# A change to a kernel

A Trainium2 kernel in raw Bass for eight cores. Each change is traced through the code before it is run; then its result is given, and at the end why.

## The reference

~~~python
import jax, jax.numpy as jnp
from jax import lax
import numpy as np
D_MODEL = 1024
BATCH = 16
SEQ = 2048
DEPTH = 2
DEC_BATCH = 8
DEC_SEQ = 64
PAST_LEN = 4096
CHUNK = 64
W_A = D_MODEL
W_B = D_MODEL
W_C = D_MODEL
CONV_A = 3
CONV_B = 31
MLP_CHUNK = 128
C_GROUPS = 8
C_GROUP_DIM = W_C // C_GROUPS
N_BRANCH = 3
EPS = 1e-6
SPLITS = [W_A, W_A, W_A, W_A, 2 * W_B, W_B, W_C, W_C, W_C, D_MODEL, D_MODEL, D_MODEL]
PROJ_DIM = sum(SPLITS)
SPLIT_IDX = [int(i) for i in np.cumsum(SPLITS)[:-1]]
kernel_name = "parallel_conv_gmlp_stream_step"
def rmsnorm(x, g):
    xf = x.astype(jnp.float32)
    y = xf * lax.rsqrt(jnp.mean(xf * xf, axis=-1, keepdims=True) + EPS)
    return (y * g.astype(jnp.float32)).astype(x.dtype)
def layernorm(x, g, b):
    xf = x.astype(jnp.float32)
    mu = jnp.mean(xf, axis=-1, keepdims=True)
    xc = xf - mu
    y = xc * lax.rsqrt(jnp.mean(xc * xc, axis=-1, keepdims=True) + EPS)
    return (y * g.astype(jnp.float32) + b.astype(jnp.float32)).astype(x.dtype)
def causal_dwconv(prev, x, w):
    xp = jnp.concatenate([prev.astype(x.dtype), x], axis=1)
    y = lax.conv_general_dilated(
        xp, w[:, None, :].astype(x.dtype), window_strides=(1,), padding="VALID",
        dimension_numbers=("NWC", "WIO", "NWC"), feature_group_count=x.shape[-1])
    return y, xp[:, -(w.shape[0] - 1):]
def chunk_spatial_mix(v, w_s, b_s):
    bn, t, _ = v.shape
    pad = (-t) % MLP_CHUNK
    vp = jnp.pad(v, ((0, 0), (0, pad), (0, 0)))
    n = (t + pad) // MLP_CHUNK
    vp = vp.reshape(bn, n, MLP_CHUNK, C_GROUPS, C_GROUP_DIM)
    mask = jnp.tril(jnp.ones((MLP_CHUNK, MLP_CHUNK), dtype=bool))
    wm = jnp.where(mask, w_s, jnp.zeros_like(w_s)).astype(v.dtype)
    s = jnp.einsum("gpq,bnqgc->bnpgc", wm, vp) + b_s.T[:, :, None].astype(v.dtype)
    return s.reshape(bn, n * MLP_CHUNK, W_C)[:, :t]
def mixer_layer(x, prev_a, prev_b, norm_g, w_in, conv_a_w, conv_b_w, conv_b_b,
                ln_b_g, ln_b_b, ln_c_g, ln_c_b, w_s, b_s, gate_b, w_branch, w_out):
    h = rmsnorm(x, norm_g)
    proj = jnp.einsum("btd,de->bte", h, w_in.astype(h.dtype))
    (a_b, a_c, a_x, a_z, b_in, b_z, c_u, c_v, c_z, g_a, g_b, g_c) = jnp.split(proj, SPLIT_IDX, axis=-1)
    conv_a_out, new_a = causal_dwconv(prev_a, a_c * a_x, conv_a_w)
    y_a = a_b * conv_a_out * jax.nn.silu(a_z)
    glu = b_in[..., :W_B] * jax.nn.sigmoid(b_in[..., W_B:])
    conv_b_out, new_b = causal_dwconv(prev_b, glu, conv_b_w)
    y_b = jax.nn.silu(layernorm(conv_b_out + conv_b_b.astype(x.dtype), ln_b_g, ln_b_b)) * jax.nn.silu(b_z)
    u = jax.nn.gelu(c_u)
    v = layernorm(jax.nn.gelu(c_v), ln_c_g, ln_c_b)
    y_c = u * chunk_spatial_mix(v, w_s, b_s) * jax.nn.silu(c_z)
    gb = gate_b.astype(x.dtype)
    m = (jax.nn.sigmoid(g_a + gb[0]) * (y_a @ w_branch[0].astype(x.dtype))
         + jax.nn.sigmoid(g_b + gb[1]) * (y_b @ w_branch[1].astype(x.dtype))
         + jax.nn.sigmoid(g_c + gb[2]) * (y_c @ w_branch[2].astype(x.dtype)))
    x = x + m @ w_out.astype(x.dtype)
    return x, new_a, new_b, v
def setup_inputs(seed: int = 0) -> dict:
    key = jax.random.key(seed)
    ks = jax.random.split(key, 20)
    nrm = lambda k, s: jax.random.normal(k, s, jnp.float32)
    return {
        "x_prompt": nrm(ks[0], (BATCH, SEQ, D_MODEL)),
        "x_sample": nrm(ks[1], (DEC_BATCH, DEC_SEQ, D_MODEL)),
        "cache_conv_a": nrm(ks[2], (DEPTH, DEC_BATCH, CONV_A - 1, W_A)),
        "cache_conv_b": nrm(ks[3], (DEPTH, DEC_BATCH, CONV_B - 1, W_B)),
        "norm_g": 1.0 + 0.05 * nrm(ks[4], (DEPTH, D_MODEL)),
        "w_in": nrm(ks[5], (DEPTH, D_MODEL, PROJ_DIM)) * D_MODEL ** -0.5,
        "conv_a_w": nrm(ks[6], (DEPTH, CONV_A, W_A)) * CONV_A ** -0.5,
        "conv_b_w": nrm(ks[7], (DEPTH, CONV_B, W_B)) * CONV_B ** -0.5,
        "conv_b_b": 0.02 * nrm(ks[8], (DEPTH, W_B)),
        "ln_b_g": 1.0 + 0.05 * nrm(ks[9], (DEPTH, W_B)),
        "ln_b_b": 0.02 * nrm(ks[10], (DEPTH, W_B)),
        "ln_c_g": 1.0 + 0.05 * nrm(ks[11], (DEPTH, W_C)),
        "ln_c_b": 0.02 * nrm(ks[12], (DEPTH, W_C)),
        "w_s": nrm(ks[13], (DEPTH, C_GROUPS, MLP_CHUNK, MLP_CHUNK)) * MLP_CHUNK ** -0.5,
        "b_s": 1.0 + 0.1 * nrm(ks[14], (DEPTH, C_GROUPS, MLP_CHUNK)),
        "gate_b": 0.02 * nrm(ks[15], (DEPTH, N_BRANCH, D_MODEL)),
        "w_branch": nrm(ks[16], (DEPTH, N_BRANCH, W_A, D_MODEL)) * W_A ** -0.5,
        "w_out": nrm(ks[17], (DEPTH, D_MODEL, D_MODEL)) * D_MODEL ** -0.5,
        "final_g": 1.0 + 0.05 * nrm(ks[18], (D_MODEL,)),
    }
def reference(x_prompt, x_sample, cache_conv_a, cache_conv_b, norm_g, w_in, conv_a_w, conv_b_w,
              conv_b_b, ln_b_g, ln_b_b, ln_c_g, ln_c_b, w_s, b_s, gate_b, w_branch, w_out, final_g):
    xp = x_prompt
    pa_list, pb_list = [], []
    for l in range(DEPTH):
        zero_a = jnp.zeros((xp.shape[0], CONV_A - 1, W_A), xp.dtype)
        zero_b = jnp.zeros((xp.shape[0], CONV_B - 1, W_B), xp.dtype)
        xp, na, nb, _ = mixer_layer(xp, zero_a, zero_b, norm_g[l], w_in[l], conv_a_w[l], conv_b_w[l],
                                    conv_b_b[l], ln_b_g[l], ln_b_b[l], ln_c_g[l], ln_c_b[l], w_s[l],
                                    b_s[l], gate_b[l], w_branch[l], w_out[l])
        pa_list.append(na)
        pb_list.append(nb)
    y_prompt = rmsnorm(xp, final_g)
    xs = x_sample
    sa_list, sb_list, sv_list = [], [], []
    for l in range(DEPTH):
        xs, na, nb, v = mixer_layer(xs, cache_conv_a[l], cache_conv_b[l], norm_g[l], w_in[l], conv_a_w[l],
                                    conv_b_w[l], conv_b_b[l], ln_b_g[l], ln_b_b[l], ln_c_g[l], ln_c_b[l],
                                    w_s[l], b_s[l], gate_b[l], w_branch[l], w_out[l])
        sa_list.append(na)
        sb_list.append(nb)
        sv_list.append(v)
    y_sample = rmsnorm(xs, final_g)
    new_conv_a_prompt = jnp.stack(pa_list, axis=0)
    new_conv_b_prompt = jnp.stack(pb_list, axis=0)
    new_conv_a_sample = jnp.stack(sa_list, axis=0)
    new_conv_b_sample = jnp.stack(sb_list, axis=0)
    new_chunk_v_sample = jnp.stack(sv_list, axis=0)
    return (y_prompt, y_sample, new_conv_a_prompt, new_conv_b_prompt, new_conv_a_sample, new_conv_b_sample, new_chunk_v_sample)
~~~

## The kernel

This version passes the check below. Parts that the changes do not touch are left out, as marked.

~~~python
import numpy as np
from contextlib import ExitStack
import concourse.bass as bass
import concourse.mybir as mybir
from concourse.bass_utils import run_bass_kernel_spmd
F32 = mybir.dt.float32
BF16 = mybir.dt.bfloat16
AF = mybir.ActivationFunctionType
ALU = mybir.AluOpType
D = 1024
DEPTH = 2
EPS = 1e-6
# ... lines 13 to 15 left out
NSLOT = 4
NTMP = 10
NPROD = 4
NBLK = 34
R_CBB, R_LBG, R_LBB, R_CA, R_NG, R_FG = 0, 1, 2, 3, 6, 7
R_HALF = 8
R_GB, R_LCG, R_CB = 8, 11, 12
NROW = 12 + KB
SPLIT = 15
class Sched:
    ENG = ("pe", "act", "dve", "pool", "sp")
    def __init__(self):
        self.streams = {e: [] for e in self.ENG}
        self.count = {e: 0 for e in self.ENG}
        self.known = {e: {} for e in self.ENG}
        self.last_w = {}
        self.readers = {}
        self.lane_n = {}
        self.free = {e: 0.0 for e in self.ENG}
        self.fin = {}
# ... lines 36 to 41 stand in the diff
        for r in reads:
            w = self.last_w.get(r)
            if w is not None:
                t = max(t, self.fin[(w[0], w[1])])
        for r in writes:
            w = self.last_w.get(r)
            if w is not None:
                t = max(t, self.fin[(w[0], w[1])])
            for key, (val, src) in self.readers.get(r, {}).items():
                t = max(t, self.fin[(key, val)])
        return t
    def op(self, eng, fn, reads=(), writes=(), lane=None, cost=0.1, pipe=0.0):
# ... lines 54 to 60 stand in the diff
        def add(tok):
            if tok is None:
                return
            key, val, src = tok
            if src is not None and src == eng and not is_dma and eng == "pe":
                return
            if deps.get(key, 0) < val:
                deps[key] = val
# ... lines 69 to 86 left out
        for key, val in deps.items():
# ... lines 88 to 90 left out
        self.free[eng] = start + cost
# ... lines 92 to 98 left out
        for key, val in deps.items():
            if kn.get(key, 0) < val:
                kn[key] = val
                waits.append((key, val))
# ... lines 103 to 109 left out
        self.streams[eng].append((waits, fn, inc))
        return tok
    def barrier(self):
# ... lines 113 to 118 left out
        for e in self.ENG:
            waits = []
            kn = self.known[e]
            for key, val in allk.items():
                if key == e and e == "pe":
                    continue
                if kn.get(key, 0) < val:
                    kn[key] = val
                    waits.append((key, val))
            if waits:
                self.streams[e].append((waits, None, None))
# ... lines 130 to 132 left out
    def get(self):
        assert self.q, "none left"
        return self.q.pop(0)
    def put(self, i):
        assert i not in self.q
        self.q.append(i)
# ... lines 139 to 156 left out
def build_program(n_seq, seq_len, samp_len=64):
# ... lines 158 to 160 left out
    def din(name, shape):
        return nc.dram_tensor(name, list(shape), F32, kind="ExternalInput").ap()
    def dout(name, shape):
        return nc.dram_tensor(name, list(shape), F32, kind="ExternalOutput").ap()
    xin = din("xin", (ntok * D,))
    wblk = din("wblk", (DEPTH, NBLK, 128, 4096))
# ... lines 167 to 179 left out
    wall = nc.dram_tensor("wall", [DEPTH, NBLK, 128, 4096], BF16, kind="Internal").ap()
    x1 = nc.dram_tensor("x1", [ntok * D], F32, kind="Internal").ap()
    S = Sched()
    es = ExitStack()
    with es:
# ... lines 185 to 187 left out
        wring = sb("wring", (128, NSLOT, 4096), BF16)
        ya = sb("ya", (128, 8, 512), BF16)
        yb = sb("yb", (128, 8, 512), BF16)
        yc = sb("yc", (128, 8, 512), BF16)
        v_t = sb("v_t", (128, 4, D), BF16)
        mT = sb("mT", (128, 8, 512), BF16)
        co = sb("co", (128, 8, 512), F32)
        gluT = sb("gluT", (128, 8, HB + 512), BF16)
        xn = sb("xn", (128, 8, 512), F32)
        xr = sb("xr", (128, 4096), F32)
        pacc = sb("pacc", (128, 2, 512), F32)
        tmp_t = sb("tmp_t", (128, NTMP, 512), F32)
        prod = sb("prod", (128, NPROD, 512), F32)
# ... lines 201 to 205 left out
        par = sb("par_t", (128, DEPTH, 8, NROW), F32)
# ... lines 207 to 211 left out
        st = sb("st", (128, 64), F32)
# ... lines 213 to 216 left out
        gv = xr[:, :].rearrange("p (s n) -> p s n", s=4)
        xb = xr[:, :].rearrange("p (c n) -> p c n", c=8)
        banks = Free(8)
        tmps = Free(NTMP)
        def B(b, n, rows=128):
            return ps[0:rows, b * 512:b * 512 + n]
        def PB(b):
            return (("ps", b),)
        def TM(t):
            return (("tmp", t),)
# ... lines 227 to 233 left out
        def ACT(out, in_, func, reads, writes, **kw):
            c = 0.055 + 0.000833 * width(out)
            if "scale" in kw or "bias" in kw:
                c += 0.12
            if "accum_out" in kw:
                c += 0.2
            want = SETS.get(func)
            if func == AF.Tanh and tset[0] not in ("g", "s"):
                want = "g"
            if want is not None and want != tset[0]:
                c += 1.29
                tset[0] = want
            S.op("act", lambda e: e.activation(out=out, in_=in_, func=func, **kw), reads=reads, writes=writes, cost=c)
# ... lines 247 to 250 left out
        def TT(out, in0, in1, op, reads, writes, eng="dve"):
            S.op(eng, lambda e: e.tensor_tensor(out=out, in0=in0, in1=in1, op=op), reads=reads, writes=writes,
                 cost=ecost(eng, out, False))
        def STT(out, in0, scalar, in1, op0, op1, reads, writes):
            S.op("dve", lambda e: e.scalar_tensor_tensor(out=out, in0=in0, scalar=scalar, in1=in1, op0=op0, op1=op1),
                 reads=reads, writes=writes, cost=ecost("dve", out, not isinstance(scalar, float)))
        def TS(out, in0, s1, op0, reads, writes, s2=None, op1=None, eng="dve"):
# ... lines 258 to 264 left out
        def COPY(out, in_, reads, writes, eng="dve"):
            S.op(eng, lambda e: e.tensor_copy(out=out, in_=in_), reads=reads, writes=writes, cost=0.15)
        def DMA(out, in_, reads, writes, lane, eng="sp", pipe=0.75):
            if eng != "sp":
                lane = eng + "_" + lane
            S.op(eng, lambda e: e.dma_start(out=out, in_=in_), reads=reads, writes=writes, lane=lane, cost=0.6, pipe=pipe)
        def PE(fn, reads, writes, cost, more=False):
# ... lines 272 to 276 left out
        def pcol(l, c, r):
            return par[:, l, c, r:r + 1]
        now = [0]
# ... lines 280 to 282 left out
        def later(n, fn):
            dseq[0] += 1
            dues.append((now[0] + n, dseq[0], fn))
# ... lines 286 to 295 left out
        class Chain:
# ... lines 297 to 308 left out
            def ready(self):
# ... lines 310 to 312 left out
                eng, reads, writes = c
# ... lines 314 to 318 left out
            def finish(self):
                while not self.done:
                    if callable(self.cond) and not self.cond():
                        ok = False
                        for ch in list(chains):
                            if ch is not self and not ch.done and (not callable(ch.cond) or ch.cond()):
                                ch.step()
                                ok = True
                                break
                        assert ok, self.name
                        continue
                    self.step()
                if self in chains:
                    chains.remove(self)
        def advance():
            for ch in list(chains):
                n = 0
                while n < 4 and not ch.done and ch.ready():
                    ch.step()
                    n += 1
                if ch.done:
# ... lines 340 to 345 stand in the diff
            S.infill = False
# ... lines 347 to 352 stand in the diff
            while dues:
                now[0] += 1
                run_due()
        plan = []
        ring = dict(next=0, use=0)
        live = set()
        slot_of = {}
        W_PHASE = {"B1": 0, "V": 4, "M": 6, "UZ": 18, "O": 22, "A": 24, "B2": 32}
        def blk_id(key):
            return W_PHASE[key[0]] + key[1]
        def emit_load(n):
            idx, l, key = plan[n]
            b = blk_id(key)
            s = n % NSLOT
# ... lines 367 to 378 stand in the diff
            n = ring["use"]
            assert plan[n][0] == idx and plan[n][2] == key, (plan[n], idx, key)
            live.add(n)
            while ring["next"] <= n:
                assert ring["next"] - NSLOT not in live
# ... lines 384 to 389 stand in the diff
            live.discard(slot_of[(idx, key)])
            ring_pump()
        def wtile(s, t, kk):
            return wring[:, s, (t * 8 + kk) * 128:(t * 8 + kk + 1) * 128]
        def proj(s, t, b, NT, rhs, reads):
            def f(e):
                ins = None
                for kk in range(8):
                    ins = e.matmul(B(b, NT), lhsT=wtile(s, t, kk), rhs=rhs(kk), start=(kk == 0), stop=(kk == 7))
                return ins
            PE(f, tuple(reads) + (("w", s),), PB(b), 8 * NT * 0.000422)
# ... lines 401 to 404 left out
        def hproj(it, s, t, b):
            h = H(it)
            NT = it["NT"]
            proj(s, t, b, NT, lambda kk: hT[:, h, kk, 0:NT], hread(it))
        def xview(ap, it):
            c0, NT = it["col"], it["NT"]
# ... lines 411 to 416 left out
        lock = [False]
        def free_lock():
            return not lock[0]
        def hi_lo(src, res, NT, k, eng):
            yield ("act", res, (("hl", k, 0),))
# ... lines 422 to 431 stand in the diff
                else:
                    t = tmps.get()
                    ACT(tmp_t[:, t, 0:NT], xt[:, c, 0:NT], AF.Square, ((xname, c),), TM(t))
                    yield (eng, TM(t), ())
                    TT(tmp_t[:, acc, 0:NT], tmp_t[:, acc, 0:NT], tmp_t[:, t, 0:NT], ALU.add, TM(acc) + TM(t), TM(acc),
# ... lines 437 to 451 left out
            ACT(B(b, NT), B(b, NT), AF.Ln, PB(b) + ("epsc",), PB(b), bias=epsc[:, 0:1])
            ACT(B(b, NT), B(b, NT), AF.Exp, PB(b), PB(b), scale=-0.5)
        def load_x(dst, dname, src, res, it):
            v = xview(src, it)
            NT = it["NT"]
            for c in range(8):
# ... lines 458 to 467 stand in the diff
            yield ok
            for c in range(8):
                yield ("dve", (("xn", c),) + PB(b), (("hT", h, c),))
# ... lines 471 to 477 stand in the diff
            l, NT = it["l"], it["NT"]
# ... lines 479 to 488 stand in the diff
            for c in range(8):
                yield ("dve", PB(b), ())
                STT(xb[:, c, 0:NT], xb[:, c, 0:NT], pcol(l, c, R_FG), B(b, NT), ALU.mult, ALU.mult,
                    (("xr", c), "par") + PB(b), (("xr", c),))
                yield ("sp", (("xr", c),), ())
                DMA(v[:, c, :], xb[:, c, 0:NT], (("xr", c),), (("yo", it["t"], c),), "xs%d" % c)
            banks.put(b)
# ... lines 496 to 499 left out
        def lnb(it):
            l, W = it["l"], it["cw"]
            e = "pool"
            prev = None
            for n in range(8):
# ... lines 505 to 513 left out
                if n == 1:
                    j0, t0 = prev
# ... lines 516 to 552 left out
            for j in range(8):
                yield ("act", (("co", j),), ())
                ACT(co[:, j, 0:W], co[:, j, 0:W], AF.Silu, (("co", j), "par"), (("co", j),), scale=pcol(l, j, R_LBG),
                    bias=pcol(l, j, R_LBB))
# ... lines 557 to 559 left out
        def dve_chain(it, chs, split):
            l, W = it["l"], it["cw"]
            bk = [banks.get() for _ in chs]
            for ci, (j, ks) in enumerate(chs):
                k = ks[0]
                kw = dict(bias=pcol(l, j, R_CBB)) if k == 0 else {}
                ACT(B(bk[ci], W), glu_in(j, k, W), AF.Identity if k == 0 else AF.Copy, (("glu", j), "par"), PB(bk[ci]),
                    scale=pcol(l, j, R_CB + k), **kw)
            n = max(len(c[1]) for c in chs)
            for i in range(1, n):
                for ci, (j, ks) in enumerate(chs):
                    if i >= len(ks):
                        continue
# ... lines 573 to 588 stand in the diff
            for j, ks in chs:
                it["fin"].append(j)
        forced = [False]
        def fill_dve():
            while dq:
                job = dq[0]
                if "gen" not in job:
                    if len(banks.q) < len(job["chs"]) + (0 if forced[0] else 3):
                        return False
# ... lines 598 to 603 stand in the diff
                    job["cond"] = next(job["gen"])
                except StopIteration:
                    dq.pop(0)
                return True
            return False
        pq = []
        pp = [0]
        def pool_job(it, chs):
            steps = []
            for i in range(max(len(c[1]) for c in chs)):
                for ci, (j, ks) in enumerate(chs):
# ... lines 615 to 621 stand in the diff
                it = job["it"]
# ... lines 623 to 635 stand in the diff
                return True
            return False
        def fill_pool():
            while pq:
                job = pq[0]
                it = job["it"]
                W = it["cw"]
# ... lines 643 to 645 left out
                ci, j, k, i, last = job["steps"][job["a"]]
                if i == 0:
                    if job["a"] < job["p"]:
                        job["a"] += 1
                        continue
                    return False
                if job["a"] not in job["fly"]:
# ... lines 653 to 658 stand in the diff
                out, ores = (co[:, j, 0:W], (("co", j),)) if full else (acc, ares)
                TT(out, acc, prod[:, p, 0:W], ALU.add, ares + (("prod", p),), ores, eng="pool")
                if full:
                    it["fin"].append(j)
                elif last:
                    it["part"] = True
# ... lines 665 to 670 left out
        def conv_finish(it):
            n = 0
            S.infill = True
            forced[0] = True
            while dq or pq:
                a = fill_act()
                b = fill_pool()
                c = fill_dve()
                n += c + b
                assert a or b or c or not (dq or pq), (dq, pq, len(banks.q))
            S.infill = False
            forced[0] = False
            return n
# ... lines 684 to 703 left out
        def ph_B1(it, prev):
            l, idx, NT = it["l"], it["n"], it["NT"]
# ... lines 706 to 760 left out
        def ph_V(it):
            l, idx, NT, h = it["l"], it["n"], it["NT"], H(it)
            chunks = []
# ... lines 764 to 768 left out
            S0, S1, E2, MM, RR, NM = 0, 4, 8, 12, 16, 20
            SR = tuple(("st", q) for q in range(6))
            for s, (c0, rows, kind) in enumerate(chunks):
                for hf in range(2):
                    b = banks.get()
                    def f(e, b=b, hf=hf, c0=c0, rows=rows):
                        ins = None
                        for kk in range(8):
                            ins = e.matmul(B(b, 512, rows), lhsT=hT[:, h, kk, c0:c0 + rows],
                                           rhs=wring[:, sV[hf], kk * 512:(kk + 1) * 512], start=(kk == 0), stop=(kk == 7))
                        return ins
                    PE(f, hread(it) + (("w", sV[hf]),), PB(b), 8 * 512 * 0.000422)
                    ACT(gv[0:rows, s, hf * 512:(hf + 1) * 512], B(b, 512, rows), AF.Gelu_apprx_tanh, PB(b),
# ... lines 782 to 801 stand in the diff
                ACT(v_t[0:rows, s, :], gv[0:rows, s, :], AF.Identity, g + (SR[4], SR[5]), (("v", s),), scale=sc, bias=bi)
                if kind == "s":
                    gb = mT[:, :, :].rearrange("p c n -> p (c n)").bitcast(F32).rearrange("p (a n) -> p a n", a=2)
                    mr = tuple(("m", j) for j in range(8))
                    DMA(gb[0:rows, 0, :], lcg_in[l].partition_broadcast(rows), (), mr, "gb")
                    DMA(gb[0:rows, 1, :], lcb_in[l].partition_broadcast(rows), (), mr, "gb")
                    ACT(gv[0:rows, s, :], gv[0:rows, s, :], AF.Identity, g + (SR[4], SR[5]), g, scale=sc, bias=bi)
# ... lines 809 to 864 stand in the diff
            s = wload(idx, ("O", half))
            for t in range(4):
                d = half * 4 + t
                b = banks.get()
                proj(s, t, b, NT, lambda kk: mT[:, kk, 0:NT], tuple(("m", c) for c in range(8)))
                if t == 3:
                    wdone(idx, ("O", half))
# ... lines 872 to 877 stand in the diff
            l, NT = it["l"], it["NT"]
            bs = banks.get()
            def f(e):
                ins = None
                n = len(it["chunks"])
                for s, (c0, rows, kind) in enumerate(it["chunks"]):
# ... lines 884 to 904 left out
        def ph_UZ(it, q, pend):
            idx, NT = it["n"], it["NT"]
            s = wload(idx, ("UZ", q))
            for jj in range(2):
# ... lines 909 to 919 left out
                tt = tmps.get()
# ... lines 921 to 1030 left out
        def prep_ws(l):
# ... lines 1032 to 1045 left out
            S.op("pool", lambda e: e.affine_select(out=wv, in_=wv, pattern=[[0, 8], [1, 128]], compare_op=ALU.is_ge,
                                                   fill=0.0, base=0, channel_multiplier=-1), reads=rw, writes=rw, cost=1.1)
            yield ("dve", rw, ())
            COPY(wsT[:, l].rearrange("p g q -> p (g q)"), wl, rw, (("wsT", l),))
            for hf in range(2):
# ... lines 1051 to 1062 left out
                yield ("dve", PB(b), ())
                o = bias_sm[:, l, hf * 4:hf * 4 + 4, :].rearrange("p g q -> p (g q)")
                TT(o, B(b, 512), bb[:, hf * 512:(hf + 1) * 512], ALU.add, PB(b) + rb, (("bsm", l),))
                TS(o, o, 0.5, ALU.mult, (("bsm", l),), (("bsm", l),))
                banks.put(b)
        items = []
# ... lines 1069 to 1075 stand in the diff
                plan.append((i["n"], i["l"], k))
        for n, it in enumerate(items):
            pv = items[n - 1] if n else None
            addp(it, *[("B1", q) for q in range(4)], ("V", 0), ("V", 1))
            if pv is not None:
                addp(pv, ("B2", 0), ("B2", 1), *[("M", q) for q in range(12)])
            addp(it, ("UZ", 0))
# ... lines 1083 to 1089 stand in the diff
        S.op("pool", lambda e: e.memset(ones[:], 1.0 / 1024.0), writes=("ones",))
        S.op("pool", lambda e: e.memset(epsc[:], EPS), writes=("epsc",))
        S.op("pool", lambda e: e.memset(mhalf[:], -0.5), writes=("mhalf",))
        S.op("pool", lambda e: e.memset(st[:], 0.0), writes=tuple(("st", q) for q in range(6)))
# ... lines 1094 to 1100 stand in the diff
        for _ in range(3):
            cp.step()
        ring_pump()
        hv = par[:, :, :, R_HALF:NROW].rearrange("p l c r -> p (l c) r")
        TS(hv, hv, 0.5, ALU.mult, ("par",), ("par",))
        for _ in g0:
            pass
        def drive(gen):
            for _ in gen:
                tick()
# ... lines 1111 to 1119 stand in the diff
            if n == 3:
# ... lines 1121 to 1171 stand in the diff
        for i, k in enumerate(keys):
            sems[k] = es.enter_context(nc.semaphore("sem%d" % i))
        block = es.enter_context(nc.Block())
        def emit(eng_handle, name):
            for waits, fn, inc in S.streams[name]:
                for key, val in waits:
                    eng_handle.wait_ge(sems[key], val)
# ... lines 1179 to 1198 left out
N_CORES = 8
def weight_blocks(w_in, w_branch, w_out):
    def tl(w, c0):
        return w[:, c0:c0 + 128].reshape(8, 128, 128).transpose(1, 0, 2).reshape(128, 1024)
    out = np.empty((DEPTH, NBLK, 128, 4096), np.float32)
    for l in range(DEPTH):
        wi = w_in[l]
        seq = []
        for j in range(8):
            seq += [tl(wi, 4096 + j * 128), tl(wi, 5120 + j * 128)]
        blocks = [np.concatenate(seq[i:i + 4], axis=1) for i in range(0, 16, 4)]
# ... lines 1210 to 1218 stand in the diff
        for j in range(8):
            seq += [tl(wi, c + j * 128) for c in (1024, 2048, 0, 3072)]
        seq += [tl(wi, 6144 + j * 128) for j in range(8)]
        blocks += [np.concatenate(seq[i:i + 4], axis=1) for i in range(0, len(seq), 4)]
        for i, b in enumerate(blocks):
            out[l, i] = b
    return out
def make_in_maps(inputs, n_cores, n_seq):
# ... lines 1227 to 1235 left out
    par = np.concatenate([
# ... lines 1237 to 1239 left out
    shared = dict(
        wblk=weight_blocks(f(inputs["w_in"]), f(inputs["w_branch"]), f(inputs["w_out"])),
        par=f(par.reshape(128, -1)),
        ws=f(f(inputs["w_s"]).transpose(0, 3, 1, 2).reshape(DEPTH, 128, 1024)),
# ... lines 1244 to 1246 left out
    for i in range(n_cores):
        m = dict(shared)
        rows = np.concatenate([xp[i * n_seq:(i + 1) * n_seq].reshape(-1, D), xs[i]], axis=0)
# ... lines 1250 to 1255 left out
def kernel(**inputs):
    xp = np.asarray(inputs["x_prompt"])
    batch, seq, _ = xp.shape
# ... lines 1259 to 1262 left out
    res = run_bass_kernel_spmd(nc, maps, core_ids=list(range(N_CORES)))
# ... lines 1264 to 1268 left out
        rows = np.concatenate([
            flat[T["col"] * D:(T["col"] + T["NT"]) * D].reshape(128, 8, T["NT"]).transpose(2, 1, 0).reshape(T["NT"], D)
            for T in tiles], axis=0)
# ... lines 1272 to 1283 left out
    return tuple(np.ascontiguousarray(o, dtype=np.float32) for o in outs)
~~~

## The check

Each version is built for the chip and then run in the instruction-level simulator with its race detector on. The run must end, and the outputs must be finite and agree with the reference within bounds. A version can fail by a data race, a semaphore race, a deadlock, NaN or inf, wrong values, a read of memory that it has not written, or a refusal by the build. The simulator fills memory that was never written with NaN and refuses most reads of bytes that still belong to an earlier tile.

## Change 1, to the kernel above

~~~diff
--- before.py
+++ after.py
@@ -36,6 +36,7 @@
         self.pipe = 0.0
         self.fill = {}
         self.infill = False
+        self.horizon = 0.0
         self.idle = []
     def est(self, reads, writes=()):
         t = 0.0
@@ -54,7 +55,8 @@
         is_dma = lane is not None
         if eng in self.fill and not self.infill:
             self.infill = True
-            while self.est(reads, writes) > self.free[eng] + 0.5 and self.fill[eng]():
+            self.horizon = self.est(reads, writes) - 0.5
+            while self.horizon > self.free[eng] and self.fill[eng]():
                 pass
             self.infill = False
         deps = {}
@@ -340,6 +342,7 @@
                     chains.remove(ch)
         def fillers():
             S.infill = True
+            S.horizon = S.free["pe"]
             for e in ("act", "dve", "pool"):
                 while S.free[e] < S.free["pe"] - 0.3 and S.fill[e]():
                     pass
@@ -347,6 +350,7 @@
         def tick():
             now[0] += 1
             run_due()
+            ring_pump()
             advance()
             fillers()
         def flush():
@@ -367,12 +371,15 @@
             if l == 0 and first_use[(l, b)] == n:
                 gate = (("xn", 7),) if 0 < n < NSLOT else ()
                 DMA(wring[:, s, :], wblk[l, b], gate, (("w", s),), "w%d" % s, eng="pool", pipe=6.6)
-                DMA(wall[l, b], wring[:, s, :], (("w", s),), (("wall", l, b),), "ws%d" % s, pipe=2.95)
             else:
                 assert ("wall", l, b) in S.last_w
                 DMA(wring[:, s, :], wall[l, b], (("wall", l, b),), (("w", s),), "w%d" % s, pipe=2.95)
         def ring_pump():
             while ring["next"] < len(plan) and ring["next"] < ring["use"] + NSLOT and ring["next"] - NSLOT not in live:
+                n = ring["next"]
+                if first_use.get((plan[n][1], blk_id(plan[n][2]))) == n and plan[n][1] == 0 and n >= NSLOT:
+                    if S.est((), (("w", n % NSLOT),)) > max(S.free["pool"], S.free["pe"]):
+                        return
                 emit_load(ring["next"])
                 ring["next"] += 1
         def wload(idx, key):
@@ -384,6 +391,10 @@
                 emit_load(ring["next"])
                 ring["next"] += 1
             ring["use"] = n + 1
+            l, b = plan[n][1], blk_id(key)
+            if l == 0 and first_use[(l, b)] == n:
+                DMA(wall[l, b], wring[:, n % NSLOT, :], (("w", n % NSLOT),), (("wall", l, b),), "ws%d" % (n % NSLOT),
+                    pipe=2.95)
             slot_of[(idx, key)] = n
             return n % NSLOT
         def wdone(idx, key):
@@ -422,10 +433,14 @@
             ACT(hl[:, k, 0, 0:NT], src, AF.Copy, res, (("hl", k, 0),))
             yield (eng, (("hl", k, 0),), (("hl", k, 1),))
             TT(hl[:, k, 1, 0:NT], src, hl[:, k, 0, 0:NT], ALU.subtract, res + (("hl", k, 0),), (("hl", k, 1),), eng=eng)
-        def rms_stats(it, xt, xname, eng):
+        def rms_stats(it, xt, xname, eng, ok=None):
             NT = it["NT"]
+            if ok is not None:
+                yield lambda: ok(0)
             acc = tmps.get()
             for c in range(8):
+                if ok is not None:
+                    yield lambda c=c: ok(c)
                 yield ("act", ((xname, c),), ())
                 if c == 0:
                     ACT(tmp_t[:, acc, 0:NT], xt[:, c, 0:NT], AF.Square, ((xname, c),), TM(acc))
@@ -458,10 +473,11 @@
                 rd = () if res is None else ((res, it["t"], c),)
                 yield ("sp", rd, ((dname, c),))
                 DMA(dst[:, c, 0:NT], v[:, c, :], rd, ((dname, c),), "%sl%d" % (dname, c))
-        def norm(it, eng, ok):
+        def norm(it, eng, ok, okm):
             l, NT, h = it["l"], it["NT"], H(it)
             for y in load_x(xn, "xn", xin if l == 0 else x1, None if l == 0 else "x1", it):
                 yield y
+            yield okm
             for y in rms_stats(it, xn, "xn", eng):
                 yield y
             b = it["rb"]
@@ -471,7 +487,8 @@
                 STT(hT[:, h, c, 0:NT], xn[:, c, 0:NT], pcol(l, c, R_NG), B(b, NT), ALU.mult, ALU.mult,
                     (("xn", c), "par") + PB(b), (("hT", h, c),))
             banks.put(b)
-        def resid(it):
+        def resid(it, ok):
+            yield ok
             for y in load_x(xb, "xr", xin if it["l"] == 0 else x1, None if it["l"] == 0 else "x1", it):
                 yield y
         def final(it, eng):
@@ -479,10 +496,11 @@
             if l < DEPTH - 1:
                 v = xview(x1, it)
                 for c in range(8):
+                    yield lambda c=c: it["o_n"] > c
                     yield ("sp", (("xr", c),), ())
                     DMA(v[:, c, :], xb[:, c, 0:NT], (("xr", c),), (("x1", it["t"], c),), "xs%d" % c)
                 return
-            for y in rms_stats(it, xb, "xr", eng):
+            for y in rms_stats(it, xb, "xr", eng, lambda c: it["o_n"] > c):
                 yield y
             b = it["rb"]
             v = xview(yo, it)
@@ -573,16 +591,16 @@
                     k, b = ks[i], bk[ci]
                     rd = (("glu", j), "par")
                     if i == len(ks) - 1 and not split:
-                        yield (j,)
+                        yield (j, PB(b))
                         STT(co[:, j, 0:W], glu_in(j, k, W), pcol(l, j, R_CB + k), B(b, W), ALU.mult, ALU.add,
                             rd + PB(b), (("co", j),))
                     else:
-                        yield ()
+                        yield (PB(b),)
                         STT(B(b, W), glu_in(j, k, W), pcol(l, j, R_CB + k), B(b, W), ALU.mult, ALU.add,
                             rd + PB(b), PB(b))
             if split:
                 j = chs[0][0]
-                yield (j, "part")
+                yield (j, "part", (("pacc", 1),))
                 TT(co[:, j, 0:W], pacc[:, 1, 0:W], B(bk[0], W), ALU.add, (("pacc", 1),) + PB(bk[0]), (("co", j),))
             for b in bk:
                 banks.put(b)
@@ -598,6 +616,9 @@
                     job["gen"] = dve_chain(job["it"], job["chs"], job["split"])
                     job["cond"] = next(job["gen"])
                 c = job["cond"]
+                if late("dve", c[-1], ()):
+                    return False
+                c = c[:-1]
                 if c and (not gate(job["it"], c[0]) or (len(c) > 1 and not job["it"]["part"])):
                     return False
                 try:
@@ -615,7 +636,11 @@
                     if i < len(ks):
                         steps.append((ci, j, ks[i], i, i == len(ks) - 1))
             pq.append(dict(it=it, chs=chs, steps=steps, p=0, a=0, fly={}))
+        def late(eng, reads, writes):
+            return not forced[0] and S.est(reads, writes) > max(S.free[eng], S.horizon)
         def fill_act():
+            while pq and pq[0]["a"] >= len(pq[0]["steps"]):
+                pq.pop(0)
             for job in pq[0:1]:
                 if job["p"] >= len(job["steps"]) or len(job["fly"]) >= NPROD:
                     return False
@@ -623,13 +648,16 @@
                 l, W = it["l"], it["cw"]
                 ci, j, k, i, last = job["steps"][job["p"]]
                 kw = dict(bias=pcol(l, j, R_CBB)) if k == 0 else {}
+                res = (("pacc", ci),) if i == 0 else (("prod", pp[0] % NPROD),)
+                if late("act", (("glu", j),), res):
+                    return False
                 if i == 0:
-                    out, res = pacc[:, ci, 0:W], (("pacc", ci),)
+                    out = pacc[:, ci, 0:W]
                 else:
                     p = pp[0] % NPROD
                     pp[0] += 1
                     job["fly"][job["p"]] = p
-                    out, res = prod[:, p, 0:W], (("prod", p),)
+                    out = prod[:, p, 0:W]
                 ACT(out, glu_in(j, k, W), AF.Identity if k == 0 else AF.Copy, (("glu", j), "par"), res,
                     scale=pcol(l, j, R_CB + k), **kw)
                 job["p"] += 1
@@ -653,6 +681,8 @@
                     return False
                 full = last and len(job["chs"][ci][1]) == KB
                 if full and not gate(it, j):
+                    return False
+                if late("pool", (("prod", job["fly"][job["a"]]),), ()):
                     return False
                 p = job["fly"].pop(job["a"])
                 acc, ares = pacc[:, ci, 0:W], (("pacc", ci),)
@@ -782,20 +812,28 @@
                         (("xr", 2 * s + hf), ("st", hf)), accum_out=st[0:rows, S0 + 4 * hf + s:S0 + 4 * hf + s + 1])
                     banks.put(b)
                     yield
-                ACT(v_t[0:rows, s, :], gv[0:rows, s, :], AF.Square, (("xr", 2 * s), ("xr", 2 * s + 1)), (("v", s), ("st", 2)),
-                    scale=1.0 / 32.0, accum_out=st[0:rows, E2 + s:E2 + s + 1])
             wdone(idx, ("V", 0))
             wdone(idx, ("V", 1))
             def c4(q):
                 return st[:, q:q + 4]
             def stats():
+                for s, (c0, rows, kind) in enumerate(chunks):
+                    g = (("xr", 2 * s), ("xr", 2 * s + 1))
+                    yield ("act", g, ())
+                    ACT(v_t[0:rows, s, :], gv[0:rows, s, :], AF.Square, g, (("v", s), ("st", 2)),
+                        scale=1.0 / 32.0, accum_out=st[0:rows, E2 + s:E2 + s + 1])
+                yield ("dve", (SR[0], SR[1], SR[2]), ())
                 TT(c4(S0), c4(S0), c4(S1), ALU.add, (SR[0], SR[1]), (SR[0],))
                 TT(c4(MM), c4(S0), c4(S0), ALU.mult, (SR[0],), (SR[3],))
                 STT(c4(MM), c4(MM), -1.0 / (D * D), c4(E2), ALU.mult, ALU.add, (SR[3], SR[2]), (SR[3],))
                 TS(c4(MM), c4(MM), 0.0, ALU.max, (SR[3],), (SR[3],), s2=EPS, op1=ALU.add)
+                yield ("pool", (SR[3],), ())
                 TT(c4(RR), c4(MM), mhalf[:, :], ALU.pow, (SR[3], "mhalf"), (SR[4],), eng="pool")
+                yield ("dve", (SR[4],), ())
                 STT(c4(NM), c4(S0), -1.0 / D, c4(RR), ALU.mult, ALU.mult, (SR[0], SR[4]), (SR[5],))
-            later(2, stats)
+                for s, (c0, rows, kind) in enumerate(chunks):
+                    yield ("act", (SR[5],), ())
+                    apply(s, c0, rows, kind)
             def apply(s, c0, rows, kind):
                 g = (("xr", 2 * s), ("xr", 2 * s + 1))
                 sc, bi = st[0:rows, RR + s:RR + s + 1], st[0:rows, NM + s:NM + s + 1]
@@ -809,56 +847,71 @@
                     TT(gv[0:rows, s, :], gv[0:rows, s, :], gb[0:rows, 0, :], ALU.mult, g + mr, g)
                     TT(gv[0:rows, s, :], gv[0:rows, s, :], gb[0:rows, 1, :], ALU.add, g + mr, g)
                     DMA(nvs[l], gv[0:rows, s, :], g, (("nvs", l),), "ov")
-            for s, (c0, rows, kind) in enumerate(chunks):
-                later(3 + s, lambda s=s, c0=c0, rows=rows, kind=kind: apply(s, c0, rows, kind))
+            def start():
+                it["vch"] = Chain(stats(), "v%d" % idx)
+            later(1, start)
+        def m_gate(it, ss, tt, j, k):
+            NT = it["NT"]
+            b = banks.get()
+            hproj(it, ss, tt, b)
+            t = tmps.get()
+            ACT(tmp_t[:, t, 0:NT], B(b, NT), AF.Tanh, PB(b) + ("par",), TM(t), scale=0.5, bias=pcol(it["l"], j, R_GB + k))
+            banks.put(b)
+            return t
+        def m_branch(it, ss, tt, k, t, nxt):
+            NT = it["NT"]
+            yk, nm = ((ya, "ya"), (yb, "yb"), (yc, "yc"))[k]
+            b = banks.get()
+            proj(ss, tt, b, NT, lambda kk: yk[:, kk, 0:NT], tuple((nm, c) for c in range(8)))
+            def ev():
+                STT(tmp_t[:, t, 0:NT], tmp_t[:, t, 0:NT], 1.0, B(b, NT), ALU.add, ALU.mult, TM(t) + PB(b), TM(t))
+                banks.put(b)
+                nxt()
+            later(1, ev)
+        def ph_Mac(it, pr, half, keep):
+            idx, NT = it["n"], it["NT"]
+            j = 2 * pr + half
+            s = wload(idx, ("M", 3 * pr + half))
+            t0 = m_gate(it, s, 0, j, 0)
+            yield
+            t2 = m_gate(it, s, 1, j, 2)
+            yield
+            m_branch(it, s, 2, 0, t0, lambda: None)
+            yield
+            def add():
+                TT(keep[j][0], tmp_t[:, t0, 0:NT], tmp_t[:, t2, 0:NT], ALU.add, TM(t0) + TM(t2), keep[j][1], eng="pool")
+                tmps.put(t2)
+                if keep[j][2] is None:
+                    tmps.put(t0)
+            if keep[j] is None:
+                keep[j] = (tmp_t[:, t0, 0:NT], TM(t0), t0)
+            m_branch(it, s, 3, 2, t2, add)
+            wdone(idx, ("M", 3 * pr + half))
+            yield
+        def ph_Mb(it, pr, keep, eng):
+            idx, NT = it["n"], it["NT"]
+            s = wload(idx, ("M", 3 * pr + 2))
+            for half in range(2):
+                j = 2 * pr + half
+                t1 = m_gate(it, s, 2 * half, j, 1)
+                yield
+                def add(j=j, t1=t1):
+                    ap, res, t0 = keep[j]
+                    TT(mT[:, j, 0:NT], ap, tmp_t[:, t1, 0:NT], ALU.add, res + TM(t1), (("m", j),), eng=eng)
+                    tmps.put(t1)
+                    if t0 is not None:
+                        tmps.put(t0)
+                m_branch(it, s, 2 * half + 1, 1, t1, add)
+                if half == 1:
+                    wdone(idx, ("M", 3 * pr + 2))
+                yield
         def ph_M(it):
-            l, idx, NT = it["l"], it["n"], it["NT"]
-            ys = ((ya, "ya"), (yb, "yb"), (yc, "yc"))
-            s = None
-            tl = 0
-            def nexttile():
-                nonlocal s, tl
-                if tl % 4 == 0:
-                    s = wload(idx, ("M", tl // 4))
-                t = tl % 4
-                tl += 1
-                return s, t
-            def donetile():
-                if tl % 4 == 0:
-                    wdone(idx, ("M", tl // 4 - 1))
-            for j in range(8):
-                tk = []
-                for k in range(3):
-                    b = banks.get()
-                    ss, tt = nexttile()
-                    hproj(it, ss, tt, b)
-                    donetile()
-                    t = tmps.get()
-                    ACT(tmp_t[:, t, 0:NT], B(b, NT), AF.Tanh, PB(b) + ("par",), TM(t), scale=0.5, bias=pcol(l, j, R_GB + k))
-                    banks.put(b)
-                    tk.append(t)
-                    yield
-                for k in range(3):
-                    b = banks.get()
-                    ss, tt = nexttile()
-                    yk, nm = ys[k]
-                    proj(ss, tt, b, NT, lambda kk, yk=yk: yk[:, kk, 0:NT], tuple((nm, c) for c in range(8)))
-                    donetile()
-                    def ev(b=b, k=k, tk=tk, j=j):
-                        t = tk[k]
-                        STT(tmp_t[:, t, 0:NT], tmp_t[:, t, 0:NT], 1.0, B(b, NT), ALU.add, ALU.mult, TM(t) + PB(b), TM(t))
-                        banks.put(b)
-                        e = "pool"
-                        if k == 1:
-                            TT(tmp_t[:, tk[0], 0:NT], tmp_t[:, tk[0], 0:NT], tmp_t[:, t, 0:NT], ALU.add,
-                               TM(tk[0]) + TM(t), TM(tk[0]), eng=e)
-                            tmps.put(t)
-                        elif k == 2:
-                            TT(mT[:, j, 0:NT], tmp_t[:, tk[0], 0:NT], tmp_t[:, t, 0:NT], ALU.add,
-                               TM(tk[0]) + TM(t), (("m", j),), eng=e)
-                            tmps.put(t)
-                            tmps.put(tk[0])
-                    later(1, ev)
+            keep = [None] * 8
+            for pr in range(4):
+                for half in range(2):
+                    for y in ph_Mac(it, pr, half, keep):
+                        yield
+                for y in ph_Mb(it, pr, keep, "pool"):
                     yield
         def ph_O(it, half):
             idx, NT = it["n"], it["NT"]
@@ -872,6 +925,7 @@
                 def ev(b=b, d=d):
                     STT(xb[:, d, 0:NT], B(b, NT), 0.5, xb[:, d, 0:NT], ALU.mult, ALU.add, PB(b) + (("xr", d),), (("xr", d),))
                     banks.put(b)
+                    it["o_n"] = d + 1
                 later(1, ev)
                 yield
         def sm(it, j, tu):
@@ -1069,7 +1123,7 @@
         for l in range(DEPTH):
             for t, T in enumerate(tiles):
                 it = dict(T)
-                it.update(l=l, t=t, n=len(items), m_done=False)
+                it.update(l=l, t=t, n=len(items), m_done=False, m_on=False, o_n=0)
                 items.append(it)
         def addp(i, *keys):
             for k in keys:
@@ -1083,7 +1137,8 @@
             if pv is not None:
                 addp(pv, ("O", 0), ("O", 1))
             addp(it, ("UZ", 1), ("UZ", 2), ("UZ", 3), *[("A", j) for j in range(8)])
-        addp(items[-1], ("B2", 0), ("B2", 1), *[("M", q) for q in range(12)], ("O", 0), ("O", 1))
+        addp(items[-1], *[("M", q) for q in range(12) if q % 3 < 2], ("B2", 0), ("B2", 1),
+             *[("M", q) for q in range(2, 12, 3)], ("O", 0), ("O", 1))
         first_use = {}
         for n, (idx, l, key) in enumerate(plan):
             first_use.setdefault((l, blk_id(key)), n)
@@ -1094,7 +1149,7 @@
         DMA(par[:, :, :, :].rearrange("p l c r -> p (l c r)"), par_in, (), ("par",), "pp", eng="act")
         DMA(chal_a[:, :, :, :].rearrange("p l c r -> p (l c r)"), ca_in, (), ("chal",), "pc", eng="act")
         DMA(chal_f[:, :, :, :].rearrange("p l c r -> p (l c r)"), cb_in, (), ("chal",), "pc", eng="act")
-        g0 = norm(items[0], "dve", lambda: True)
+        g0 = norm(items[0], "dve", lambda: True, lambda: True)
         for _ in range(9):
             next(g0)
         cp = Chain(prep_ws(0), "ws0")
@@ -1111,9 +1166,11 @@
         def conv_l1():
             t = [now[0]]
             for b in range(NBLK):
-                yield lambda: now[0] >= t[0]
-                t[0] = now[0] + 18
-                DMA(wall[1, b], wblk[1, b], (), (("wall", 1, b),), "cv%d" % (b % 4), eng="pool", pipe=6.6)
+                for hf in range(2):
+                    yield lambda: now[0] >= t[0]
+                    t[0] = now[0] + 11
+                    hs = slice(hf * 2048, hf * 2048 + 2048)
+                    DMA(wall[1, b][:, hs], wblk[1, b][:, hs], (), (("wall", 1, b),), "cv%d" % (b % 4), eng="pool", pipe=3.3)
         for n, it in enumerate(items):
             pv = items[n - 1] if n else None
             nx = items[n + 1] if n + 1 < len(items) else None
@@ -1121,51 +1178,64 @@
                 Chain(conv_l1(), "cv")
             cn = None
             if nx is not None:
-                cn = Chain(norm(nx, "pool", (lambda pv=pv: pv is None or pv["m_done"])), "norm%d" % nx["n"])
+                cn = Chain(norm(nx, "pool", (lambda pv=pv: pv is None or pv["m_done"]),
+                                (lambda pv=pv: pv is None or pv["m_on"])), "norm%d" % nx["n"])
             drive(ph_B1(it, pv))
             drive(ph_V(it))
             if pv is not None:
                 cr = []
-                later(5 + len(it["chunks"]), lambda pv=pv, cr=cr: cr.append(Chain(resid(pv), "res%d" % pv["n"])))
+                later(1, lambda pv=pv, cr=cr, it=it: cr.append(
+                    Chain(resid(pv, lambda: it["vch"].done), "res%d" % pv["n"])))
                 pv["lnb"].finish()
+                if n == 1:
+                    cp.finish()
                 drive(ph_B2(pv, it))
+                pv["m_on"] = True
                 drive(ph_M(pv))
                 pv["m_done"] = True
             pend = []
             if n == 0:
                 flush()
                 cp.finish()
-                cp = Chain(prep_ws(1), "ws1")
+            it["vch"].finish()
             drive(ph_UZ(it, 0, pend))
             cf = []
             if pv is not None:
                 cr[0].finish()
+                cf.append(Chain(final(pv, "pool"), "final%d" % pv["n"]))
                 drive(ph_O(pv, 0))
                 drive(ph_O(pv, 1))
-                later(2, lambda pv=pv, cf=cf: cf.append(Chain(final(pv, "pool"), "final%d" % pv["n"])))
             for q in range(1, 4):
                 drive(ph_UZ(it, q, pend))
             while pend:
                 sm(it, *pend.pop(0))
+            if n == 0:
+                cp = Chain(prep_ws(1), "ws1")
             drive(ph_A(it))
-            if n == 0:
-                cp.finish()
-            it["left"] = conv_finish(it)
+            if nx is not None:
+                conv_finish(it)
             for c in cf:
                 c.finish()
             if cn is not None:
                 cn.finish()
-        flush()
         it = items[-1]
-        Chain(resid(it), "res").finish()
+        cr = Chain(resid(it, lambda: True), "res")
+        NT = it["NT"]
+        keep = [(xn[:, j, 0:NT], (("xn", j),), None) for j in range(8)]
+        for j in range(8):
+            drive(ph_Mac(it, j // 2, j % 2, keep))
+        conv_finish(it)
         it["lnb"].finish()
         drive(ph_B2(it, None))
-        drive(ph_M(it))
+        for pr in range(4):
+            drive(ph_Mb(it, pr, keep, "dve"))
         flush()
+        cr.finish()
+        cf = Chain(final(it, "dve"), "final")
         drive(ph_O(it, 0))
         drive(ph_O(it, 1))
         flush()
-        Chain(final(it, "dve"), "final").finish()
+        cf.finish()
         S.barrier()
         sems = {}
         keys = [e for e in Sched.ENG if S.count[e] > 0] + [("dma", lane) for lane in S.lane_n]
@@ -1210,9 +1280,12 @@
         for h in range(2):
             blocks.append(wi[:, 8192 + h * 512:8192 + (h + 1) * 512].reshape(8, 128, 512).transpose(1, 0, 2).reshape(128, 4096))
         seq = []
-        for j in range(8):
-            seq += [tl(wi, 10240 + k * 1024 + j * 128) for k in range(3)]
-            seq += [tl(w_branch[l, k], j * 128) for k in range(3)]
+        for p in range(4):
+            for j in (2 * p, 2 * p + 1):
+                seq += [tl(wi, 10240 + k * 1024 + j * 128) for k in (0, 2)]
+                seq += [tl(w_branch[l, k], j * 128) for k in (0, 2)]
+            for j in (2 * p, 2 * p + 1):
+                seq += [tl(wi, 11264 + j * 128), tl(w_branch[l, 1], j * 128)]
         for j in range(8):
             seq += [tl(wi, 7168 + j * 128), tl(wi, 9216 + j * 128)]
         seq += [tl(w_out[l], j * 128) for j in range(8)]
~~~

### Trace

1. Hunks in order.
- `Sched`: new `horizon`, set in `op` and `fillers`; a time estimate only.
- `tick` calls `ring_pump()`.
- `emit_load` loses the store to `wall`; `ring_pump` may return early; `wload` now stores slot `n % NSLOT` to `wall[l, b]`.
- `rms_stats`, `norm`, `resid`, `final` gain conditions `ok`, `okm`, `it["o_n"] > c`.
- `dve_chain` yields carry a resource; `fill_dve`, `fill_act`, `fill_pool` test `late`; `fill_act` pops finished jobs.
- `ph_V`: Square, stats and `apply` move into chain `it["vch"]`; touches `gv` (`xr`), `v_t`, `st`, `mT`.
- `ph_M` splits into `ph_Mac`, `ph_Mb` with `keep`; touches `tmp_t`, banks, `mT`, `xn`.
- `ph_O` sets `o_n`; items gain `m_on`, `o_n`.
- The last item's plan is reordered.
- `conv_l1` writes `wall[1, b]` in two column halves.
- Main loop and tail reordered; `weight_blocks` reorders the M tiles.

2. Ring. Is `wall[0, b]` stored before its reload and before the slot is reused? `addp` gives each item 4+2+4+8 = 18 own entries and 16 for `pv`, 34 in all, equal to `NBLK`. B1 blocks sit at plan 0..3 and again at 18..21. M blocks of item 0 are first used inside item 1 and reloaded 34 entries later. The prefetch reaches at most `ring["use"] + NSLOT`, 4 ahead, so the store in `wload` precedes the reload and the assert on `S.last_w` holds. The load into the same slot, entry n+4, needs `next < use + 4`, true only once `use = n + 1`; the store follows that line directly and is recorded as a reader of `("w", s)`. The early return only delays, since `wload` forces `while ring["next"] <= n`. Closed.

3. Weight layout. Per pair p the sequence has 4+4+4 tiles: block 3p holds gate 0, gate 2, branch 0, branch 2 of j = 2p; block 3p+1 the same for 2p+1; block 3p+2 holds gate 1, branch 1 for each j. Column 11264 = 10240 + 1024 is gate 1. `ph_Mac` uses tiles 0, 1, 2, 3 with k = 0, 2, 0, 2; `ph_Mb` uses `2*half` and `2*half+1` with k = 1. Tail: j = 0..7 asks for M 0, 1, 3, 4, 6, 7, 9, 10, then B2, then 2, 5, 8, 11, as planned. The layouts agree.

4. `keep` in the loop. `keep[j] = (tmp t0, TM(t0), t0)`; `add` writes t0 + t2 into t0 in place, frees t2, and keeps t0 because `keep[j][2]` is not None. Each `ev` is due one tick later, so the `ev` of t0 runs at the third yield and that of t2 at the fourth. `ph_Mb` adds t1 into `mT[:, j]` and frees both. At most two kept tmps plus two working ones against `NTMP = 10`; `okm` holds back the norm's tmps until `m_on`. Other holders are left out. In the tail `keep` points at `xn[:, j]` under `("xn", j)`; the last item has no `nx`, and its own norm finished at `cn.finish()`, so `xn` is free.

5. `vch`. Item 0: `flush()` runs `later(1, start)` before `it["vch"].finish()`. Later items pass many ticks in `ph_B2`. The `resid` chain is created by a due after `start`, and `load_x` into `xb` is emitted only when `vch.done`, so every read of `gv` is recorded first. All Squares write `("st", 2)`, with distinct columns `E2 + s`, on ScalarE, and `add` drops same-engine waits only for `"pe"`. For a sample chunk `apply` writes `mT` under `mr`; the `resid` gate does not cover that against `ph_M(pv)`. The chain advances up to 4 steps a tick when its estimate allows, and the first `mT` write comes after `ph_B2` and nine more ticks. A late `apply` would give wrong values; the body of `ready` is left out, so this stays possible only.

6. `final`. The chain starts after `cr[0].finish()`; each c needs `o_n > c`, set after the `STT` of d = c, for d = 0..7. `ph_O`'s own ticks run the last `ev` before `c.finish()`; the tail flushes first. No stall remains.

7. Fill functions. `dve_chain` yields `(j, PB(b))`, `(PB(b),)`, `(j, "part", res)`; stripping the last entry restores the old tuples `(j,)`, `()`, `(j, "part")`. `late` is false under `forced`, so `conv_finish` still drains. In `fill_act` `res` uses `pp[0] % NPROD` before the increment, the same p as written.

8. `prep_ws(1)` is now finished at n = 1 before `ph_B2`; layer 1 starts much later. Its buffers lie in lines left out.

9. `conv_l1`. The two halves write columns 0..2047 and 2048..4095 of `wall[1, b]`, disjoint bytes, cast on the GpSimd queue, which is the legal queue for a cast. Both declare the write `("wall", 1, b)` and both use lane `"pool_cv%d" % (b % 4)`, one semaphore per lane. Do two DMAs fly on that semaphore together? Let the lane stand at 16k. Half 0 raises it to 16(k+1), half 1 to 16(k+2). The second DMA writes a resource whose last writer is half 0. `add` skips a token only with `not is_dma and eng == "pe"`, so a token from the first half becomes a wait at 16(k+1) on the Pool stream before half 1 issues. The lines that collect write-after-write tokens are left out; `est` prints the same rule, `for r in writes: w = self.last_w.get(r)`. The Trainium skill, "DMA: Bandwidth & Descriptors", warns that a wait on a shared semaphore can be met by another DMA's increments; with half 1 issued after 16(k+1), the reader's wait at 16(k+2) covers both halves.

10. Across blocks on one lane. b = 0 and b = 4 share lane 0 with different resource names. A wait for 32 (block 0 whole) could be met by block 4's increments only if block 4 issues while block 0's half 1 is in flight. Between them the Pool stream issues blocks 1..3 with three waits on other lanes, none on value 32 of lane 0. Whether `op` chains a lane to its previous value is in lines left out; the printed lines neither show nor exclude this race.

11. Timing of `wall[1, ·]`. The chain now needs 68 × 11 = 748 ticks against 34 × 18 = 612. It starts at n = 3. Two sequences of 2048 at 512 columns give 8 tiles, or 9 with a separate sample tile, so layer 1 starts at n = 8 or 9; `tiles` is left out. Ticks per item: B1 about 16 or more, V 8, B2 8, M 4 × 12 = 48, O 8, UZ 16, A 32, near 136. Five items give about 680, six about 816. Blocks are needed late in proportion: block 24+ (A) at ticks 528 onward of the chain, B2 blocks 32, 33 complete at tick about 740 but are first used in the second item of layer 1, and B1 blocks 0..3 are done by tick 90. With 680 ticks, 30 blocks are done when layer 1 begins and block 31 at about 700, before `ph_A` ends about 130 ticks later. The assert holds, and no half-written block is loaded.

12. Weighing. No fault is certain on the printed lines. Possible ones, in order of meeting: `tmps` or `banks` running out at build time, a late `apply` onto `mT`, the lane sharing of step 10. The riskiest new access is the second half-write to `wall[1, b]`, closed by its declared write `(("wall", 1, b),)` with `add` keeping DMA tokens. The forecast is a pass.

Verdict before the run: it passes the check (chance of passing: 66 in 100).

### Result

The version produced NaN or inf.

~~~text
NonfiniteError: mT has 64 nan elements, 0.13020833333333331%
~~~

## Trying a fix

Step 5 left this open. The 64 NaNs fit one column over the 64 sample `rows`: `gb` broadcasts fp32 into `mT`, and a low half reads as bf16 NaN. 49152 elements is likely 128 × `NT` = 384. `apply` must be emitted before `ph_M(pv)`; finishing `vch` there orders it.

~~~diff
--- before.py
+++ after.py
@@ -1191,4 +1191,6 @@
                     cp.finish()
                 drive(ph_B2(pv, it))
+                if any(c[2] == "s" for c in it["chunks"]):
+                    it["vch"].finish()
                 pv["m_on"] = True
                 drive(ph_M(pv))
~~~

The sample item's chain, with its loads into `gb` and the two `TT` reads, is now emitted before any `ph_Mb` writes `mT`, so the declared resources order the rest. The ticks of `ph_B2` have already run `start`, so `it["vch"]` exists, and its conditions are tuples that `finish` steps through. No tile or bank is added. The remaining risk is a second fault hidden behind the NaN, such as the lane sharing of step 10 or the buffers of `prep_ws(1)`. Chance of passing: 82 in 100.

The patched version passed the check.

The pass bears out that a late `apply` damaged `mT`; it does not show which column held the NaNs, and the version was not run on a chip. The patch cures the order for sample items alone, the only ones whose `apply` writes `mT`, and gives up the overlap of that item's `vch` with `ph_M(pv)`. A forced finish in front of the first `("m", j)` write of `ph_Mb` would be another place. `it["chunks"]` is set by then: the removed line `later(5 + len(it["chunks"]), ...)` read it straight after `ph_V`.

## Why change 1 failed

By the code's rule, `Sched` orders accesses as they are emitted. A late `apply` takes `mr` as its write, so its DMA waits for the `("m", j)` writes of `ph_Mb` and then overwrites them: the loss is ordered, and no race is reported. Before the change, `later(3 + s, ...)` ran `apply` a fixed few ticks after `ph_V`, ahead of the first `mT` write of `ph_M(pv)`. The emitted order is fixed at build, so a chip would lose the same data.

The trace in hindsight. Step 5 reached the place: "the `resid` gate does not cover that against `ph_M(pv)`". It then settled for "this stays possible only", and step 12 ranked it below a pass. The printed main loop shows the only forced point, `it["vch"].finish()`, after `drive(ph_M(pv))`, while the fixed `later(3 + s, ...)` was removed. That made it the riskiest new access, not the half-write to `wall`.

"A late `apply` would give wrong values" missed that fp32 bytes read as bf16 can be NaN. "Nine more ticks" holds: the 8 yields of `ph_Mac` and the first of `ph_Mb` tick in full, and the `ev` runs in `run_due()` of the tenth tick, before that tick's `advance()`. Step 11 took 512-column tiles, but the message points to a narrower width.

The lane sharing of step 10 stands in the patched version too. The race detector reported nothing there, but the lines that would show the order on the lane are left out, and no chip was run.

To carry over. When a step that borrows another phase's buffer as scratch moves from a fixed delay into a chain advanced by estimates, find the line that forces it to finish before the owner's first write. Declared resources only enforce the emitted order, and scratch of another dtype can read back as NaN.
